# A change to a kernel

A Trainium2 kernel in raw Bass. Each change is traced through the code before it is run; then its result is given, and at the end why.

## The inputs

From the reference program:

~~~python
D_MODEL = 1024
BATCH = 1
SEQ = 512
DEPTH = 2
HEAD_DIM = 64
N_TOK_HEADS = 12
N_KV_HEADS = 3
GQA_GROUP = N_TOK_HEADS // N_KV_HEADS
N_MEM_HEADS = 4
N_MEM = 256
Q_W = N_TOK_HEADS * HEAD_DIM
KV_W = N_KV_HEADS * HEAD_DIM
QM_W = N_MEM_HEADS * HEAD_DIM
IN_W = Q_W + 2 * KV_W + QM_W
MIX_WIDTH = Q_W + QM_W
D_FF = -(-8 * D_MODEL // (3 * 256)) * 256
N_MIXERS = 3
BLOCK = 128
A_RADIUS = 128
C_GROUPS = ((128, 1), (512, 4), (2048, 16))
ROPE_THETA = 500000.0
ROPE_DIMS = HEAD_DIM // 4
AXIAL_THETA = 10000.0
GRID_W = 64
EPS = 1e-6
N_A = (DEPTH + 2) // N_MIXERS
N_B = (DEPTH + 1) // N_MIXERS
ATTN_SCALE = HEAD_DIM ** -0.5
DEPTH_2 = 1
RW_HEADS = 8
RW_HEAD_DIM = 64
RW_DIM = RW_HEADS * RW_HEAD_DIM
W_LORA = 64
A_LORA = 64
G_LORA = 128
GN_EPS = 64e-5
MLA_HEADS = 8
QK_NOPE = 64
QK_ROPE = 32
V_HEAD = 64
Q_LORA = 384
KV_LORA = 256
ROPE_THETA_2 = 10000.0
Q_BLOCK = 128
N_GROUPS = 4
EXPERTS_PER_GROUP = 8
N_EXPERTS = N_GROUPS * EXPERTS_PER_GROUP
TOP_K = 2
D_EXPERT = 256
def setup_inputs(seed=0):
    out = dict(first_inputs(seed))
    for name, value in second_inputs(seed + 1).items():
        if name != "x":
            out[name + "_2"] = value
    return out
def setup_inputs(seed=0):
    import zlib
    import numpy as np
    out = dict(_drawn_inputs(seed))
    spreads = {}
    factors = {'mem_norm_g': 2.865,
     'attn_sink': 8.0,
     'qk_norm_g': 7.762,
     'g_ffn_post': 2.87,
     'mix_norm_g_2': 5.446,
     'rw_w_up_2': 27.824,
     'rw_a0_2': 5.454,
     'rw_k_k_2': 24.824,
     'rw_k_a_2': 3.383,
     'rw_gn_w_2': 46.59,
     'rw_gn_b_2': 55.077,
     'mla_g_qa_2': 8.0,
     'mla_g_kva_2': 7.623,
     'ffn_norm_g_2': 14.521,
     'moe_b_group_2': 38.606,
     'moe_b_router_2': 44.701,
     'final_norm_g_2': 7.788}
    for name, (base, spread) in spreads.items():
        noise = np.random.default_rng([zlib.crc32(name.encode()), seed]).standard_normal(out[name].shape)
        drawn = base * np.exp(spread * noise) if base else spread * noise
        out[name] = __import__('jax').numpy.asarray(drawn.astype(out[name].dtype))
    for name, factor in factors.items():
        out[name] = (out[name] * factor).astype(out[name].dtype)
    return out
~~~

## The kernel

This version passes the check below. Parts that the changes do not touch are left out, as marked.

~~~python
from contextlib import ExitStack, nullcontext
import numpy as np
import concourse.bass as bass
from concourse import mybir
F32 = mybir.dt.float32
I32 = mybir.dt.int32
F32R = mybir.dt.float32r
U32 = mybir.dt.uint32
ALU = mybir.AluOpType
ACT = mybir.ActivationFunctionType
AX = mybir.AxisListType.X
P = 128
NT = 4
S = 512
# ... lines 15 to 21 left out
CONST = {}
def const_table():
    parts, at = [], [0]
    def put(name, a):
        a = np.asarray(a, np.float32)
        if a.ndim == 1:
            a = np.broadcast_to(a[None, :], (P, a.shape[0]))
        a = a.reshape(P, -1)
        CONST[name] = (at[0], at[0] + a.shape[1])
        at[0] += a.shape[1]
        parts.append(a)
    p = np.arange(P)
    s, t = p[:, None], p[None, :]
    put("ident", np.eye(P))
    put("bones", (s // 64 == t // 64))
    put("bmean", (s // 64 == t // 64) / 64.0)
    put("ident64", (s % 64 == np.arange(64)[None, :]))
    put("ones", np.ones((P, P)))
    put("triu", s < t)
    band = np.zeros((P, 384), np.float32)
    band[:, 0:128] = np.where(t >= s, 0.0, NEG)
    band[:, 256:384] = np.where(t <= s, 0.0, NEG)
    put("band", band)
# ... lines 45 to 55 stand in the diff
    def angles(pos, dims, theta):
        inv = (theta ** (-(np.arange(0, dims, 2, dtype=np.float32) / np.float32(dims)))).astype(np.float32)
        return pos.astype(np.float32)[..., None] * inv
    a = angles(tok, 16, 500000.0)
    put("cosp", np.cos(a))
    put("sinp", np.sin(a))
    a = np.stack([angles(tok // 64, 32, 10000.0), angles(tok % 64, 32, 10000.0)], 2)
    put("cosx", np.cos(a))
    put("sinx", np.sin(a))
    put("invf", (np.float32(10000.0) ** (-np.arange(0, 32, 2, dtype=np.float32) / np.float32(32))).astype(np.float32))
    put("iota", np.arange(128))
# ... lines 67 to 75 left out
class Count:
    def same(self, *a, **k):
# ... lines 78 to 80 left out
    dma_start = indirect_dma_start = wait_ge = then_inc = sem_inc = same
# ... lines 82 to 86 left out
    last = None
class Mark:
    counting = True
    def __init__(self, sem, by, step=1):
        self.sem, self.by, self.step, self.n, self.at = sem, by, step, 0, {}
    def up(self, *name):
        self.n += self.step
        self.at[name] = self.n
        self.by.last = (self.sem, self.n)
        return self.sem, self.step
    def __getitem__(self, name):
        name = name if isinstance(name, tuple) else (name,)
        return self.sem, (self.at.get(name, self.step) if Mark.counting else self.at[name])
def build(nc, I, out, hn_scr, y_scr, x_scr, consts):
    with ExitStack() as ctx:
        marks = []
        def mark(name, by, step=1):
            marks.append(Mark(ctx.enter_context(nc.semaphore(name)), by, step))
            return marks[-1]
        pe, vec, act, pool, queue = [Order() for _ in range(5)]
# ... lines 107 to 110 left out
        def place(name, col, n, dt=F32):
            assert 0 <= col and col + n <= AR_N, (name, col, n)
            if dt == F32:
                return arena[:, col:col + n]
            return nc.alloc_sbuf_tensor_at(name, [P, n], dt, offset=arena_at + 4 * col)[:, :]
# ... lines 116 to 121 left out
        X = i4(Xf)
# ... lines 123 to 126 left out
        C = place("C", top, NCONST)
        k_ = lambda n: C[:, CONST[n][0]:CONST[n][1]]
        ident = k_("ident")
        g0 = -(-(top + NCONST) // 8) * 8
        GC = place("GC", g0, 104)[:, 0:103]
        goff, o_ = {}, 0
# ... lines 133 to 137 left out
        st = place("st", st0, 900)
# ... lines 139 to 164 left out
        seat, freed = {}, [None] * 8
        class Turn:
            def __init__(self, ids):
                self.ids, self.n = list(ids), 0
        allb, mainb, sideb = Turn(range(8)), Turn(range(6)), Turn((6, 7))
        def bank(e, key, by, step, of=allb):
            b = of.ids[of.n % len(of.ids)]
            of.n += 1
            if freed[b] is not None:
                e.wait_ge(*freed[b][0][freed[b][1]])
            freed[b] = (by, step)
            seat[key if isinstance(key, tuple) else (key,)] = b
            return ps[b]
        held = lambda *key: ps[seat.get(key, 0) if Mark.counting else seat[key]]
        def mm(e, o, l, r, start, stop):
            return e.matmul(o, l, r, start=start, stop=stop, skip_group_check=True)
        def mm3(e, o, l, r, start, stop):
# ... lines 182 to 184 left out
        def tr(e, o, i):
            n = i.shape[0]
            return e.transpose(o, i, ident[0:n, 0:n])
        jobs = []
        def w3(ap, k0, k1, c0, c1):
            return ap[k0 * P:k1 * P, c0:c1].rearrange("(k p) n -> p k n", p=P)
        def slot_w(n, off=0, k=8):
            return lambda s: s[:, off:off + k * n].rearrange("p (k n) -> p k n", n=n)
        for l in range(2):
            jobs.append([(slot_w(512), w3(I["w_mem_kv"][l], 0, 8, 0, 512))])
            for c0, n in ((0, 512), (512, 512), (1024, 384)):
                jobs.append([(slot_w(n), w3(I["w_in"][l], 0, 8, c0, c0 + n))])
# ... lines 197 to 199 left out
                jobs.append([(slot_w(256), w3(I["w_gate_up"][l], 0, 8, 256 * c, 256 * c + 256)),
                             (slot_w(256, 2048), w3(I["w_gate_up"][l], 0, 8, 2816 + 256 * c, 3072 + 256 * c))])
            for k0, k1 in ((0, 8), (8, 16), (16, 22)):
# ... lines 203 to 209 stand in the diff
                jobs.append([(lambda s: s[0:64, 0:512], I["rw_w_up_2"][0]),
                             (lambda s: s[64:128, 0:512], I["rw_a_up_2"][0]),
                             (lambda s: s[:, 512:1024], I["rw_g_up_2"][0])])
# ... lines 213 to 216 left out
        for c0 in range(0, D, 256):
            jobs.append([(slot_w(256, 0, 4), w3(I["w_branch_rw_2"][0], 0, 4, c0, c0 + 256)),
                         (slot_w(256, 1024, 4), w3(I["w_branch_mla_2"][0], 0, 4, c0, c0 + 256))])
            jobs.append([(slot_w(256), w3(W2, 0, 8, 2464 + c0, 2720 + c0)),
                         (slot_w(256, 2048), w3(W2, 0, 8, 3488 + c0, 3744 + c0))])
        for h in range(2):
            jobs.append([(slot_w(512), w3(I["w_out_2"][0], 0, 8, 512 * h, 512 * h + 512))])
        MKV = lambda l: 23 * l
        QKVJ = lambda l, c: 23 * l + 1 + c
# ... lines 226 to 232 stand in the diff
        d_ring = [mark(f"slot{s}_in", queue, 16) for s in range(3)]
        d_row, d_xio, d_hn = mark("row_in", queue, 16), mark("x_kept", queue, 16), mark("hn_out", queue, 16)
        d_fill = mark("y_filled", queue, 16)
        slot_done = {}
        def slot(j):
            return SL[j % 3][0]
        def load(e, j):
            if j >= 3:
                m, step = slot_done.get(j - 3, (d_ring[0], j - 3))
# ... lines 242 to 258 left out
        NS = {tag: (small(4), small(4)) for tag in NORMS}
# ... lines 260 to 265 left out
        def g_root(e, ms, rs, wait, *name):
            e.wait_ge(*wait)
            e.tensor_tensor(rs, ms, nhalf[:, 0:1], ALU.pow).then_inc(*g_pow.up(*name))
        def v_norm_tile(e, tag, i):
            src, nt, D_, scr, g, dst = NORMS[tag]
            ms, rs = [a[:, i:i + 1] for a in NS[tag]]
            e.wait_ge(*a_norm[tag, i])
            e.tensor_scalar(ms, ms, eps6, None, ALU.add).then_inc(*v_norm.up(tag, "ms", i))
# ... lines 274 to 297 left out
        def a_split(e, hi, view, *name):
            e.wait_ge(*v_half[name])
            e.activation(view(hi[1]), view(hi[0]), ACT.Copy).then_inc(*a_half.up(*name))
# ... lines 301 to 336 left out
        def a_mkv_layer(e, l):
            if l:
                e.wait_ge(*v_post["dn", l - 1, "end"])
            for i in range(2):
                e.wait_ge(*p_mkv["mkv", l, i])
                bk = held("mkv", l, i)
                e.activation(KM[:, i, :], bk[:, 0:256], ACT.Copy).then_inc(*a_mkv.up("km", l, i))
                e.activation(VM[:, i, :], bk[:, 256:512], ACT.Copy).then_inc(*a_mkv.up("vm", l, i))
            for i in range(2):
                e.wait_ge(*p_mkv["kms", l, i, 0])
                e.activation(KMS[:, :, 0:2, i * P:(i + 1) * P], held("kms", l, i, 0).rearrange("p (v h q) -> p v h q", v=2, h=2),
                             ACT.Copy).then_inc(*a_mkv.up("kms", l, i, 0))
# ... lines 349 to 369 left out
        TM = place("TM", U0 + 9728, 1024)
        QST = place("QST", U0 + 9728, 4096, F32R).rearrange("p (b h t) -> p b h t", b=2, h=4)
        KST = place("KST", U0 + 13824, 2048, F32R).rearrange("p (b v t) -> p b v t", b=2, v=2)
        CHUNKS = ((0, 512), (512, 512), (1024, 384))
        on_act = lambda l, i, c: l == 1 or (4 * c + i) % 2 == 0
        moved = lambda l, i, c: (a_qkv if on_act(l, i, c) else v_qkv)["out", l, i, c]
        def p_qkv_bank(e, l, i, c):
            c0, n = CHUNKS[c]
# ... lines 378 to 400 left out
        def a_qkv_bank(e, l, i, c):
            c0, n = CHUNKS[c]
            e.wait_ge(*p_qkv["qkv", l, i, c])
            e.activation(QKV[:, i, c0:c0 + n], held("qkv", l, i, c)[:, 0:n], ACT.Copy).then_inc(*a_qkv.up("out", l, i, c))
        def v_qkv_bank(e, l, i, c):
            c0, n = CHUNKS[c]
            e.wait_ge(*p_qkv["qkv", l, i, c])
            e.tensor_copy(QKV[:, i, c0:c0 + n], held("qkv", l, i, c)[:, 0:n]).then_inc(*v_qkv.up("out", l, i, c))
        def v_rotate(e, m, dst1, dst2, x1, x2, c, s, t1, t2, *name):
            e.wait_ge(*vec.last)
            e.tensor_tensor(t1, x1, s, ALU.mult).then_inc(*m.up(*name, 1))
# ... lines 412 to 417 left out
            e.tensor_tensor(dst2, dst2, t1, ALU.add).then_inc(*m.up(*name))
# ... lines 419 to 429 left out
        def v_head_norm(e, i):
            H = QKV[:, i, 0:960].rearrange("p (h d) -> p h d", d=64)
            sq = PBf[:, 0:960].rearrange("p (h d) -> p h d", d=64)
            ms, rs = TM[:, 0:15], TM[:, 16:31]
# ... lines 434 to 437 left out
            e.tensor_reduce(ms, sq, AX, ALU.add).then_inc(*v_qkv.up("sum", i))
            e.wait_ge(*vec.last)
            e.tensor_scalar(ms, ms, 1 / 64.0, eps6, ALU.mult, ALU.add).then_inc(*v_qkv.up("mean", i))
            e.wait_ge(*a_qkv["root", i])
            e.reciprocal(rs, ms).then_inc(*v_qkv.up("rs", i))
            e.wait_ge(*vec.last)
            e.tensor_tensor(H, H, rs.unsqueeze(2).broadcast_to((P, 15, 64)), ALU.mult).then_inc(*v_qkv.up("h", i))
# ... lines 445 to 456 left out
        def a_head_root(e, i):
            ms = TM[:, 0:15]
            e.wait_ge(*v_qkv["mean", i])
            e.activation(ms, ms, ACT.Sqrt).then_inc(*a_qkv.up("root", i))
# ... lines 461 to 490 left out
        def p_scores(e, u):
            for h in range(4):
                by = (v_att, ("max", u["name"], h)) if u["mask"] is not None else (a_att, ("exp", u["name"], h))
                bk = bank(e, ("s", u["name"], h), *by)
                pairs = u["qk"](h)
# ... lines 496 to 606 left out
        def v_prepare(e, l, g, i):
            hl = HL[i % 2]
            c0 = 256 * g if g < 3 else 1152
# ... lines 610 to 720 left out
            e.tensor_tensor(HT[:, 4 * q:4 * q + 4, i * P:(i + 1) * P], k4(held(tag, "T", i, q)),
                            g[:, 4 * q:4 * q + 4].unsqueeze(2).broadcast_to((P, 4, P)), ALU.mult).then_inc(
                *v_post.up(*tag, "out", i, q))
        tile_of = lambda i: lambda ap: k3(ap)[:, :, i * P:(i + 1) * P]
        def v_post_step(e, tag, i):
# ... lines 726 to 744 left out
            if i < NT:
                e.wait_ge(*g_pow[(*tag, "x", i)])
                if i >= 2:
                    e.wait_ge(*p_post[(*tag, "T", i - 2, 1)])
# ... lines 749 to 807 left out
        def p_gate_up(e, l):
            hh = (k3(T16r), k3(HTr))
            for c in range(11):
# ... lines 811 to 815 left out
                for q in range(2):
                    for j in range(2):
                        bk = bank(e, ("gu", l, c, q, j), v_gu, ("t1" if j == 0 else "t2", l, c, q))
                        for k in range(8):
                            o_ = j * 2048 + k * 256 + q * P
# ... lines 821 to 918 left out
        ZH, ZL = both("ZH", U0 + 7168, 4096), both("ZL", U0 + 11264, 4096)
# ... lines 920 to 923 left out
        def p_columns(e):
            first = p_rows(e, 0)
            hh = (k3(ZH[1]), k3(ZL[1]))
            for s4, (c0, nc_) in enumerate(ZC):
# ... lines 928 to 930 left out
                for q in range(nc_):
                    c = c0 + q
                    bk = bank(e, ("z", c), a_z, ("zi", c), mainb)
                    for k in range(8):
                        if s4 == 0 and q == 0 and k % 2 == 0:
                            e.wait_ge(*a_half["zh", k // 2])
                        o_ = (k * nc_ + q) * P
# ... lines 938 to 979 left out
        def a_columns(e):
            first = a_rows(e, 0)
            for q in range(4):
                c = slice(1024 * q, 1024 * q + 1024)
                e.wait_ge(*v_half["zh", q])
                e.activation(ZH[1][:, c], ZH[0][:, c], ACT.Copy).then_inc(*a_half.up("zh", q))
            seen = 0
            for s4, (c0, nc_) in enumerate(ZC):
                for q in range(nc_):
# ... lines 989 to 997 left out
                    e.activation(ZI[:, c % 2, 1:513], held("z", c), ACT.Copy).then_inc(*a_z.up("zi", c))
# ... lines 999 to 1008 left out
        before_c = {c: [d for d in zorder[:x] if d % 2 == c % 2][-1] for x, c in enumerate(zorder) if x >= 2}
        p_rw, v_rw, a_rw, g_rw = [mark(n, o) for n, o in (
            ("rw_bank", pe), ("rw_step", vec), ("rw_moved", act), ("rw_mask", pool))]
        v4 = lambda ap: ap.rearrange("p (m n) -> p m n", m=4)
        i8 = lambda ap: ap.rearrange("p (i n) -> p i n", i=8)
        by_half = lambda ap, cc: ap.rearrange("p (m c n) -> p m c n", c=2, n=64)[:, :, cc, :]
        SETS = []
        for q, base_ in enumerate((place("SET0", 0, 2560), at("SET1", 7168, 2560))):
            SETS.append((v4(base_[:, 0:1024]), base_[:, 1024:1536], base_[:, 1536:2048], base_[:, 2048:2560], small(8)))
        y_, yc, q_ = [place(n, 2560 + 512 * q, 512) for q, n in enumerate(("yv", "yc", "yq"))]
        o_ = [9728]
# ... lines 1020 to 1033 stand in the diff
        wu, au, gu = misc[0:64, 0:512], misc[64:128, 0:512], misc[:, 512:1024]
        def item(it):
            hh, m = it // 4, it % 4
            return m, hh, slice(64 * hh, 64 * hh + 64)
        pairs = [(m, m + 4) for m in range(4)]
        def p_rows(e, j):
            D_ = SETS[j % 2]
            cs = slice(j * P, (j + 1) * P)
            loaded(e, MISCJ)
            e.wait_ge(*v_z["g"])
            bk = bank(e, ("w", j), a_rw, ("w", j), sideb)
            mm(e, bk, wu[:, cs], Z[0:64, 12, :], True, True).then_inc(*p_rw.up("w", j))
            bk = bank(e, ("a", j), a_rw, ("a", j), sideb)
            mm(e, bk, au[:, cs], Z[64:128, 12, :], True, True).then_inc(*p_rw.up("a", j))
# ... lines 1048 to 1053 left out
            mm(e, bk, k_("bones"), D_[3], True, True).then_inc(*p_rw.up("kk", j))
# ... lines 1055 to 1058 left out
            mm(e, bk, k_("bones"), T1, True, True).then_inc(*p_rw.up("bon", j))
            yield
        def a_rows(e, j):
# ... lines 1062 to 1065 left out
            e.activation(T0, held("w", j), ACT.Tanh, bias=w0h[:, js], scale=0.5).then_inc(*a_rw.up("w", j))
            e.wait_ge(*p_rw["a", j])
            e.activation(T4, held("a", j), ACT.Tanh, bias=a0h[:, js], scale=0.5).then_inc(*a_rw.up("a", j))
# ... lines 1069 to 1071 left out
            e.activation(T2, T1, ACT.Exp).then_inc(*a_rw.up("up", j))
            e.activation(T3, T1, ACT.Exp, scale=-1.0).then_inc(*a_rw.up("down", j))
            e.wait_ge(*v_rw["shift", j])
            e.activation(T0, T0, ACT.Exp).then_inc(*a_rw.up("e0", j))
# ... lines 1076 to 1079 left out
            e.activation(BON, BON, ACT.Sqrt).then_inc(*a_rw.up("kk", j))
            for _ in range(8):
                yield
        def v_rows(e, j):
            ARt, KH, BH, BON, Wc = SETS[j % 2]
# ... lines 1085 to 1087 left out
            e.wait_ge(*a_rw["w", j])
            e.tensor_scalar(T0, T0, C1, C1, ALU.mult, ALU.add).then_inc(*v_rw.up("w", j))
            e.wait_ge(*vec.last)
            e.tensor_tensor_scan(T1, k_("keep"), T0, 0.0, ALU.mult, ALU.add).then_inc(*v_rw.up("scan", j))
# ... lines 1092 to 1095 left out
            e.wait_ge(*a_rw["a", j])
# ... lines 1097 to 1106 left out
            e.wait_ge(*a_rw["kk", j])
# ... lines 1108 to 1111 left out
            e.wait_ge(*a_rw["e0", j])
            e.wait_ge(*vec.last)
            e.scalar_tensor_tensor(ARt[:, :, 0:128], v4(T0), -1.0, v4(T5), ALU.mult, ALU.mult).then_inc(*v_rw.up("at", j))
            yield
            e.tensor_tensor(ARt[:, :, 128:256], v4(T2), v4(r_), ALU.mult).then_inc(*v_rw.up("rt", j))
# ... lines 1117 to 1124 left out
            e.tensor_tensor(KH, T0, T3, ALU.mult).then_inc(*v_rw.up("kh", j))
            e.tensor_tensor(BH, T5, T3, ALU.mult).then_inc(*v_rw.up("bh", j))
# ... lines 1127 to 1130 left out
            e.wait_ge(*p_rw["bon", j])
            e.tensor_tensor(BON, held("bon", j), v_, ALU.mult).then_inc(*v_rw.up("ready", j))
        def p_gate(e, j, of):
# ... lines 1134 to 1140 stand in the diff
            e.wait_ge(*v_rw["sq", j])
            bk = bank(e, ("var", j), v_rw, ("var", j), sideb)
            mm(e, bk, k_("bmean"), q_, True, True).then_inc(*p_rw.up("var", j))
            for _ in range(4):
                yield
            if j < 3:
                p_gate(e, j, sideb)
            yield
        def a_group_norm(e, j):
# ... lines 1150 to 1152 left out
            e.activation(q_, q_, ACT.Sqrt).then_inc(*a_rw.up("dev", j))
            for _ in range(4):
                yield
        def v_group_norm(e, j):
# ... lines 1157 to 1159 left out
            e.tensor_tensor(yc, y_, held("mean", j), ALU.subtract).then_inc(*v_rw.up("yc", j))
# ... lines 1161 to 1167 left out
            e.wait_ge(*a_rw["dev", j])
# ... lines 1169 to 1177 left out
            e.tensor_tensor(yc, yc, BON, ALU.add).then_inc(*v_rw.up("yb", j))
            e.wait_ge(*p_rw["gate", j])
            e.wait_ge(*vec.last)
            e.tensor_tensor(Z[:, j, :], yc, held("gate", j), ALU.mult).then_inc(*v_rw.up("yr", j))
# ... lines 1182 to 1201 stand in the diff
                bk = bank(e, ("T", j, x), a_rw, ("T", j, x), mainb)
# ... lines 1203 to 1224 stand in the diff
            yield
            e.wait_ge(*p_rw["us", j])
            e.activation(AU[:, :, 64:128], i8(held("us", j)), ACT.Copy).then_inc(*a_rw.up("us", j))
            yield
        def v_front(e, j):
# ... lines 1230 to 1253 stand in the diff
            GM, Vt = GMS[j % 2], VT[j % 2]
            for lv, n in enumerate(LEVELS):
                x = lv % 2
# ... lines 1257 to 1293 stand in the diff
            t.then_inc(*p_rw.up("f", j))
# ... lines 1295 to 1322 stand in the diff
            for q in range(2):
                e.wait_ge(*p_rw["pp", j, q])
                e.activation(PP[:, 4 * q:4 * q + 4, :], v4(held("pp", j, q)), ACT.Copy).then_inc(*a_rw.up("pp", j, q))
            yield
            yield
# ... lines 1328 to 1390 stand in the diff
        def a_scan(e, j):
            for _ in range(7):
                yield
        def v_scan(e, j):
# ... lines 1395 to 1418 stand in the diff
                next(other, None)
            for _ in other:
                pass
        def recurrence(e, front, middle, scan, group_norm, rows):
            for _ in front(e, 0):
# ... lines 1424 to 1439 left out
        GX = both("GX", 0, 4096)
# ... lines 1441 to 1490 left out
        def a_latent(e, other):
# ... lines 1492 to 1494 left out
            for name, dst, n in (("cq", CQ, 384), ("ck", CK, 288)):
                for i in range(NT):
                    if i % 2 == 0:
                        e.wait_ge(*p_la[name, i])
                        e.activation(dst[:, i, :], held(name, i)[:, 0:n], ACT.Copy).then_inc(*a_la.up(name, i))
# ... lines 1500 to 1506 left out
            for i in range(NT):
                e.wait_ge(*p_la["qu", i, 0])
                e.activation(QS[:, i, 0:4, :], held("qu", i, 0)[:, 0:384].rearrange("p (h d) -> p h d", h=4),
                             ACT.Copy).then_inc(*a_la.up("qu", i, 0))
            for i in range(NT):
                for h in range(2):
                    e.wait_ge(*p_la["kv", i, h])
                    b4 = held("kv", i, h).rearrange("p (h d) -> p h d", h=4)
                    e.activation(KF[:, i, 4 * h:4 * h + 4, 0:64], b4[:, :, 0:64], ACT.Copy).then_inc(*a_la.up("k", i, h))
                    e.activation(VV[:, i, 4 * h:4 * h + 4, :], b4[:, :, 64:128], ACT.Copy).then_inc(*a_la.up("v", i, h))
            for q in range(4):
                a_split(e, GX, chunk(1024 * q), "gx", q)
            for g in range(2):
                for s, dst in ((0, QTh), (1, KTh)):
                    for h in (0, 2):
                        e.wait_ge(*p_la["hT", g, s, h])
                        e.activation(dst[0:96, h, :], held("hT", g, s, h)[0:96, :], ACT.Copy).then_inc(
                            *a_la.up("hT", g, s, h))
                a_attention(e, 2, order_of(2, g))
        def v_latent(e, other):
# ... lines 1527 to 1531 left out
            e.wait_ge(*a_rw["e0", 3])
# ... lines 1533 to 1538 left out
            e.tensor_scalar(nn, ang, float(1 / (2 * np.pi)), None, ALU.mult).then_inc(*mk)
# ... lines 1540 to 1557 left out
            e.tensor_scalar(nn, nn, -1.0, float(np.pi / 2), ALU.mult, ALU.add).then_inc(*mk)
# ... lines 1559 to 1583 left out
            e.tensor_copy(KF[:, :, :, 64:96], CK[:, :, 256:288].unsqueeze(2).broadcast_to((P, 4, 8, 32))).then_inc(*v_la.up("kf"))
# ... lines 1585 to 1596 left out
        def p_branches(e):
            hh = (k3(GX[1]), k3(HTr))
            e.wait_ge(*v_rw["yr", 3])
            e.wait_ge(*v_att["o", (2, 1, 3)])
            for q in range(4):
# ... lines 1602 to 1614 left out
                for c in range(2):
                    for br in range(2):
                        bk = bank(e, ("ga", q, c, br), a_ga, ("tanh", q, c, br))
                        for k in range(8):
                            o_ = br * 2048 + k * 256 + c * P
# ... lines 1620 to 1662 left out
        def v_hn_turn(e, i):
            fng = gcol("ffn_norm_g_2")
            for q in range(2):
                e.wait_ge(*p_ou["hn", i, q])
                e.tensor_tensor(HT[:, 4 * q:4 * q + 4, i * P:(i + 1) * P], k4(held("hn", i, q)),
                                fng[:, 4 * q:4 * q + 4].unsqueeze(2).broadcast_to((P, 4, P)), ALU.mult).then_inc(
# ... lines 1669 to 1689 left out
        def v_out_stage(e):
# ... lines 1691 to 1693 left out
            for h in range(2):
                if h == 0:
                    v_take(e, OUTJ(1), 4096)
                for i in range(NT):
                    xs = X[:, i, 512 * h:512 * h + 512]
# ... lines 1699 to 1791 left out
            e.tensor_tensor(MM_[:, i, :], OH[:, 0, i, :], OH[:, 1, i, :], ALU.add).then_inc(*v_ro.up("both", i))
# ... lines 1793 to 1813 left out
        def v_router(e):
# ... lines 1815 to 1822 left out
            two = lambda ap: ap.unsqueeze(1).broadcast_to((P, 2, 4, 32))
# ... lines 1824 to 1968 left out
        def v_expert_x(e, n):
            for hf in range(2):
                e.wait_ge(*p_mo["xT", n, hf])
                e.tensor_tensor(XTm[n % 2][:, 4 * hf:4 * hf + 4, :], k4(held("xT", n, hf)),
                                fg[:, 4 * hf:4 * hf + 4].unsqueeze(2).broadcast_to((P, 4, P)), ALU.mult).then_inc(
# ... lines 1974 to 2010 left out
        def a_expert_down(e, n):
            e.wait_ge(*p_mo["aT", n])
            e.activation(AT_[n % 2], held("aT", n)[:, 0:256].rearrange("p (k t) -> p k t", k=2), ACT.Copy).then_inc(
# ... lines 2014 to 2017 left out
            e.activation(YB[n % 2][:, 0:512], held("y", n, 0), ACT.Copy).then_inc(*a_mo.up("y", n, 0))
# ... lines 2019 to 2052 left out
                    e.sem_inc(m.sem, m.at.get(("last",), 0) - m.at["first",])
# ... lines 2054 to 2139 left out
        def tensor(e):
# ... lines 2141 to 2145 left out
            for l in range(2):
# ... lines 2147 to 2154 left out
                p_attention(e, l, order_of(l))
                p_wo(e, l)
                p_gate_up(e, l)
# ... lines 2158 to 2164 stand in the diff
            p_out(e)
            p_router(e)
            experts(e, (p_mo,), x=p_expert_x, up=p_expert_up, down=p_expert_down)
# ... lines 2168 to 2303 left out
~~~

## The check

Each version is built for the chip and then run in the instruction-level simulator with its race detector on. The run must end, and the outputs must be finite and agree with the reference within bounds. A version can fail by a data race, a semaphore race, a deadlock, NaN or inf, wrong values, a read of memory that it has not written, or a refusal by the build. The simulator fills memory that was never written with NaN and refuses most reads of bytes that still belong to an earlier tile.

## Change 1, to the kernel above

~~~diff
--- before.py
+++ after.py
@@ -45,11 +45,10 @@
     causal = np.zeros((P, 512), np.float32)
     causal[:, 384:] = np.where(t <= s, 0.0, NEG)
     put("causal", causal)
-    same = s // 64 == t // 64
-    strict, incl = same & (t > s), same & (t >= s)
-    put("mgram", np.concatenate([strict, incl, strict, incl], 1))
-    up = lambda n: (s // (2 * n) == t // (2 * n)) & (s % (2 * n) < n) & (t % (2 * n) >= n)
-    put("low1", up(1).T)
+    sc, tc = s % 64, t[:, 0:64]
+    put("mgram", np.concatenate([tc > sc, tc >= sc, tc > sc, tc >= sc], 1))
+    up = lambda n: (sc // (2 * n) == tc // (2 * n)) & (sc % (2 * n) < n) & (tc % (2 * n) >= n)
+    put("low1", (sc // 2 == tc // 2) & (sc > tc))
     for n in (1, 2, 4, 8, 16, 32):
         put(f"up{n}", up(n))
     tok = np.arange(S).reshape(NT, P).T
@@ -203,7 +202,7 @@
                 for h in range(2):
                     jobs.append([(slot_w(512, 0, k1 - k0), w3(I["w_down"][l], k0, k1, 512 * h, 512 * h + 512))])
         W2 = I["w_in_2"][0]
-        for c0, n in ((1536, 256), (0, 512), (0, 0), (512, 512), (1024, 512)):
+        for c0, n in ((1536, 256), (0, 512), (512, 512), (1024, 512), (0, 0)):
             if n:
                 jobs.append([(slot_w(n), w3(W2, 0, 8, c0, c0 + n))])
             else:
@@ -226,7 +225,7 @@
         WOJ = lambda l, h: 23 * l + 4 + h
         GUJ = lambda l, c: 23 * l + 6 + c
         DNJ = lambda l, n: 23 * l + 17 + n
-        ZJ, MISCJ, CQJ, CKJ, QUJ, KVJ = (46, 47, 49, 50), 48, 51, 52, 53, 54
+        ZJ, MISCJ, CQJ, CKJ, QUJ, KVJ = (46, 47, 48, 49), 50, 51, 52, 53, 54
         BRJ, GTJ, OUTJ = (lambda q: 55 + 2 * q), (lambda q: 56 + 2 * q), (lambda h: 63 + h)
         d_const, d_mem, d_gain, d_x, d_small = [mark(n, queue, 16) for n in (
             "const_in", "mem_in", "gains_in", "x_in", "small_in")]
@@ -1020,14 +1019,16 @@
         def buf(name, n):
             o_[0] += n
             return at(name, o_[0] - n, n)
-        Vt0, Kt, Bt = [v4(buf(n, 512)) for n in ("Vt", "Kt", "Bt")]
-        VT = [Vt0, v4(place("Vt1", 9216, 512))]
-        GMS = [i8(buf("GM0", 4096)), i8(place("GM1", 16384, 4096))]
-        XX, AU = i8(buf("XX", 2048)), i8(buf("AU", 1024))
-        LM = [i8(buf(f"LM{x}", 1024)) for x in range(2)]
-        T1b, PP, Q2 = i8(buf("T1b", 1024)), i8(buf("PP", 1024)), v4(buf("Q2", 512))
+        VT = [v4(buf(f"Vt{x}", 512)) for x in range(2)]
+        GMS = [i8(buf(f"GM{x}", 2048)) for x in range(2)]
+        Kt, Bt, Q2 = [v4(buf(n, 512)) for n in ("Kt", "Bt", "Q2")]
+        XX, AU, PP, T1b = [i8(buf(n, c)) for n, c in (("XX", 1024), ("AU", 1024), ("PP", 1024), ("T1b", 512))]
+        LM = [i8(buf(f"LM{x}", 512)) for x in range(2)]
         Fm, Ec, Sst = buf("Fm", 512), buf("Ec", 512), buf("Sst", 512)
+        o_[0] = 24576
         T0, T1, T2, T3, T4, T5 = [buf(f"T{x}", 512) for x in range(6)]
+        LOW, HIGH = slice(0, 64), slice(64, 128)
+        SIDES = (LOW, HIGH)
         C1 = -0.5 * float(np.exp(-0.5))
         LEVELS = (2, 4, 8, 16, 32)
         misc = slot(MISCJ)
@@ -1134,7 +1135,7 @@
             bk = bank(e, ("gate", j), v_rw, ("yr", j), of)
             mm(e, bk, gu[:, j * P:(j + 1) * P], Z[:, 13, :], True, True).then_inc(*p_rw.up("gate", j))
         def p_group_norm(e, j):
-            e.wait_ge(*v_rw["y", j])
+            e.wait_ge(*v_rw["y", j, 1])
             bk = bank(e, ("mean", j), v_rw, ("yc", j), sideb)
             mm(e, bk, k_("bmean"), y_, True, True).then_inc(*p_rw.up("mean", j))
             yield
@@ -1182,20 +1183,25 @@
         def p_front(e, j):
             ARt, KH, BH, BON, Wc = SETS[j % 2]
             GM, Vt, v_ = GMS[j % 2], VT[j % 2], Z[:, 8 + j, :]
+            of_chunk = lambda ap, m, cc: ap[:, m * P + 64 * cc:m * P + 64 * cc + 64]
             e.wait_ge(*v_rw["ready", j])
-            for two in pairs:
-                bks = [bank(e, ("gm", j, it), v_rw, ("gm", j, it), mainb) for it in two]
-                for x, L in ((0, BH), (256, KH)):
-                    for it, bk in zip(two, bks):
-                        m, hh, hs = item(it)
-                        t = mm(e, bk[:, x:x + 256], L[hs, m * P:(m + 1) * P], ARt[hs, m, :], True, True)
-                t.then_inc(*p_rw.up("gm", j, two[0]))
+            for mp in range(2):
+                bks = [bank(e, ("gm", j, mp, hh), v_rw, ("gm", j, mp, hh), mainb) for hh in range(2)]
+                for m in (2 * mp, 2 * mp + 1):
+                    for x, L in ((0, BH), (128, KH)):
+                        for cc, cr in enumerate(SIDES):
+                            for hh, hs in enumerate(SIDES):
+                                o0 = m % 2 * 256 + x
+                                t = mm(e, bks[hh][cr, o0:o0 + 128].rearrange("p (x n) -> p x n", x=2), of_chunk(L, m, cc)[hs],
+                                       ARt[hs, m, :].rearrange("p (x c n) -> p x c n", x=2, c=2)[:, :, cc, :], True, True)
+                t.then_inc(*p_rw.up("gm", j, mp))
                 yield
-            bks = [bank(e, ("low", j, q), v_rw, ("low", j, q), mainb) for q in range(2)]
-            for two in pairs:
-                for q, it in enumerate(two):
-                    m, hh, hs = item(it)
-                    t = mm(e, bks[q][:, m * P:(m + 1) * P], ARt[hs, m, 0:128], BH[hs, m * P:(m + 1) * P], True, True)
+            bks = [bank(e, ("low", j, hh), v_rw, ("low", j, hh), mainb) for hh in range(2)]
+            for m in range(4):
+                for cc, cr in enumerate(SIDES):
+                    for hh, hs in enumerate(SIDES):
+                        t = mm(e, bks[hh][cr, m * 64:m * 64 + 64], ARt[hs, m, 64 * cc:64 * cc + 64], of_chunk(BH, m, cc)[hs],
+                               True, True)
             t.then_inc(*p_rw.up("low", j))
             for x, src in enumerate((lambda m: v_[:, m * P:(m + 1) * P], lambda m: KH[:, m * P:(m + 1) * P],
                                      lambda m: BH[:, m * P:(m + 1) * P], lambda m: ARt[:, m, 0:128])):
@@ -1203,22 +1209,26 @@
                 for m in range(4):
                     t = tr(e, bk[:, m * P:(m + 1) * P], src(m))
                 t.then_inc(*p_rw.up("T", j, x))
-            yield
+                if x % 2:
+                    yield
             bk = bank(e, ("us", j), a_rw, ("us", j), mainb)
-            e.wait_ge(*v_rw["gm", j, 7])
+            e.wait_ge(*v_rw["gm", j, 1, 1])
             e.wait_ge(*a_rw["T", j, 0])
             for it in range(8):
                 m, hh, hs = item(it)
-                t = mm(e, bk[:, it * 64:it * 64 + 64], GM[:, it, 256:384], Vt[:, m, hs], True, True)
+                for cr in SIDES:
+                    t = mm(e, bk[cr, it * 64:it * 64 + 64], GM[cr, it, 128:192], Vt[cr, m, hs], True, True)
             t.then_inc(*p_rw.up("us", j))
             yield
         def a_front(e, j):
-            for _ in range(4):
-                yield
+            yield
+            yield
             halves_of = lambda ap: ap.rearrange("p (m h n) -> p m h n", m=4, h=2)
             for x, dst in enumerate((VT[j % 2], Kt, Bt)):
                 e.wait_ge(*p_rw["T", j, x])
                 e.activation(dst, v4(held("T", j, x)), ACT.Copy).then_inc(*a_rw.up("T", j, x))
+                if x == 1:
+                    yield
             e.wait_ge(*p_rw["T", j, 3])
             e.activation(AU.rearrange("p (h m) n -> p m h n", h=2)[:, :, :, 0:64], halves_of(held("T", j, 3)), ACT.Copy).then_inc(
                 *a_rw.up("T", j, 3))
@@ -1230,24 +1240,28 @@
             GM = GMS[j % 2]
             if j > 1:
                 e.wait_ge(*p_rw["y", j - 2])
-            for two in pairs:
-                e.wait_ge(*p_rw["gm", j, two[0]])
-                for it in two:
-                    e.tensor_tensor(GM[:, it, :], held("gm", j, it), k_("mgram"), ALU.mult).then_inc(*v_rw.up("gm", j, it))
+            for mp in range(2):
+                e.wait_ge(*p_rw["gm", j, mp])
+                for hh in range(2):
+                    e.tensor_tensor(GM[:, 4 * hh + 2 * mp:4 * hh + 2 * mp + 2, :],
+                                    held("gm", j, mp, hh).rearrange("p (i n) -> p i n", i=2),
+                                    k_("mgram").unsqueeze(1).broadcast_to((P, 2, 256)), ALU.mult).then_inc(
+                        *v_rw.up("gm", j, mp, hh))
                 yield
-            bc = lambda n: k_(n).unsqueeze(1).broadcast_to((P, 4, P))
             e.wait_ge(*p_rw["low", j])
             if j:
                 e.wait_ge(*p_rw["pp", j - 1, 1])
-            for q in range(2):
-                xs, xt = XX[:, 4 * q:4 * q + 4, 0:128], XX[:, 4 * q:4 * q + 4, 128:256]
-                e.tensor_tensor(xs, v4(held("low", j, q)), bc("low1"), ALU.mult).then_inc(*v_rw.up("low", j, q))
-                if q == 0:
-                    e.wait_ge(*v_rw["gm", j, 7])
-                e.tensor_tensor(xt, GM[:, 4 * q:4 * q + 4, 0:128], bc("up1"), ALU.mult).then_inc(*v_rw.up("up", j, q))
-                e.wait_ge(*vec.last)
-                e.tensor_tensor(xs, xs, bc("ident"), ALU.add).then_inc(*v_rw.up("xs", j, q))
-                e.tensor_tensor(xt, xt, bc("ident"), ALU.add).then_inc(*v_rw.up("x0", j, q))
+            for hh in range(2):
+                e.tensor_tensor(XX[:, 4 * hh:4 * hh + 4, 0:64], held("low", j, hh)[:, 0:256].rearrange("p (m n) -> p m n", m=4),
+                                k_("low1").unsqueeze(1).broadcast_to((P, 4, 64)), ALU.mult).then_inc(*v_rw.up("low", j, hh))
+            e.wait_ge(*v_rw["gm", j, 1, 1])
+            e.tensor_tensor(XX[:, :, 64:128], GM[:, :, 0:64], k_("up1").unsqueeze(1).broadcast_to((P, 8, 64)), ALU.mult).then_inc(
+                *v_rw.up("up", j))
+            yield
+            e.wait_ge(*vec.last)
+            e.tensor_tensor(XX.rearrange("p i (x n) -> p i x n", x=2), XX.rearrange("p i (x n) -> p i x n", x=2),
+                            k_("ident64").unsqueeze(1).unsqueeze(1).broadcast_to((P, 8, 2, 64)), ALU.add).then_inc(
+                *v_rw.up("x0", j))
             yield
             yield
         def p_middle(e, j):
@@ -1257,37 +1271,39 @@
                 e.wait_ge(*g_rw["lm", j, lv])
                 for q in range(2):
                     bk = bank(e, ("t1", j, lv, q), a_rw, ("t1", j, lv, q), mainb)
-                    e.wait_ge(*(v_rw["x", j, lv - 1, 2 * q + 1] if lv else v_rw["x0", j, q]))
+                    e.wait_ge(*(v_rw["x", j, lv - 1, q] if lv else v_rw["x0", j]))
                     for r in range(4):
                         it = 4 * q + r
-                        t = mm(e, bk[:, r * P:(r + 1) * P], LM[x][:, it, :], XX[:, it, 0:128], True, True)
+                        for cr in SIDES:
+                            t = mm(e, bk[cr, r * 64:r * 64 + 64], LM[x][cr, it, :], XX[cr, it, 0:64], True, True)
                     t.then_inc(*p_rw.up("t1", j, lv, q))
                     yield
-                for q in range(4):
+                for q in range(2):
                     bk = bank(e, ("x", j, lv, q), v_rw, ("x", j, lv, q), mainb)
-                    e.wait_ge(*a_rw["t1", j, lv, q // 2])
-                    for r in range(2):
-                        it = 2 * q + r
+                    e.wait_ge(*a_rw["t1", j, lv, q])
+                    for r in range(4):
+                        it = 4 * q + r
                         if n < 32:
-                            mm(e, bk[:, r * 256:r * 256 + 128], XX[:, it, 128:256], T1b[:, it, :], True, True)
-                        t = mm(e, bk[:, r * 256 + 128:r * 256 + 256], T1b[:, it, :], XX[:, it, 128:256], True, True)
+                            for cr in SIDES:
+                                mm(e, bk[cr, r * P:r * P + 64], XX[cr, it, 64:128], T1b[cr, it, :], True, True)
+                        for cr in SIDES:
+                            t = mm(e, bk[cr, r * P + 64:r * P + 128], T1b[cr, it, :], XX[cr, it, 64:128], True, True)
                     t.then_inc(*p_rw.up("x", j, lv, q))
-                    if q % 2:
-                        yield
+                    yield
             e.wait_ge(*a_rw["us", j])
             for q in range(2):
                 bk = bank(e, ("pp", j, q), a_rw, ("pp", j, q), mainb)
-                e.wait_ge(*v_rw["x", j, 4, 2 * q + 1])
+                e.wait_ge(*v_rw["x", j, 4, q])
                 for r in range(4):
                     it = 4 * q + r
-                    t = mm(e, bk[:, r * P:r * P + 128], XX[:, it, 128:256], AU[:, it, :], True, True)
+                    for cr in SIDES:
+                        t = mm(e, bk[cr, r * P:r * P + 128], XX[cr, it, 64:128], AU[cr, it, :], True, True)
                 t.then_inc(*p_rw.up("pp", j, q))
             yield
-            rows_of = (slice(0, 64), slice(64, 128))
             fb = [bank(e, ("f", j, cc), v_rw, ("f", j, cc), mainb) for cc in range(2)]
             e.wait_ge(*a_rw["pp", j, 1])
             for two in pairs:
-                for cc, cr in enumerate(rows_of):
+                for cc, cr in enumerate(SIDES):
                     for it in two:
                         m, hh, hs = item(it)
                         t = mm(e, fb[cc][hs, m * 64:m * 64 + 64], PP[cr, it, 0:64], Bt[cr, m, hs], True, True)
@@ -1295,28 +1311,39 @@
             yield
             eb_ = [bank(e, ("e", j, cc), v_rw, ("e", j, cc), mainb) for cc in range(2)]
             for two in pairs:
-                for cc, cr in enumerate(rows_of):
+                for cc, cr in enumerate(SIDES):
                     for it in two:
                         m, hh, hs = item(it)
                         mm(e, eb_[cc][hs, m * 64:m * 64 + 64], Bt[cr, m, hs], PP[cr, it, 64:128], True, False)
-                for cc, cr in enumerate(rows_of):
+                for cc, cr in enumerate(SIDES):
                     for it in two:
                         m, hh, hs = item(it)
                         t = mm(e, eb_[cc][hs, m * 64:m * 64 + 64], Kt[cr, m, hs], Vt[cr, m, hs], False, True)
             t.then_inc(*p_rw.up("e", j))
-            bk = bank(e, ("q2", j), v_rw, ("q2", j), mainb)
+            qb = [bank(e, ("q2", j, cc), v_rw, ("q2", j, cc), mainb) for cc in range(2)]
             for two in pairs:
-                for it in two:
-                    m, hh, hs = item(it)
-                    t = mm(e, bk[hs, m * P:(m + 1) * P], PP[:, it, 0:64], GM[:, it, 128:256], True, True)
+                for cc, cr in enumerate(SIDES):
+                    for it in two:
+                        m, hh, hs = item(it)
+                        t = mm(e, qb[cc][hs, m * 64:m * 64 + 64], PP[cr, it, 0:64], GM[cr, it, 64:128], True, True)
             t.then_inc(*p_rw.up("q2", j))
+            yb = [bank(e, ("y", j, cc), v_rw, ("y", j, cc), sideb) for cc in range(2)]
+            for two in pairs:
+                for cc, cr in enumerate(SIDES):
+                    for it in two:
+                        m, hh, hs = item(it)
+                        mm(e, yb[cc][hs, m * 64:m * 64 + 64], PP[cr, it, 64:128], GM[cr, it, 64:128], m == 0, False)
+                for cc, cr in enumerate(SIDES):
+                    for it in two:
+                        m, hh, hs = item(it)
+                        mm(e, yb[cc][hs, m * 64:m * 64 + 64], Vt[cr, m, hs], GM[cr, it, 192:256], False, False)
             yield
         def a_middle(e, j):
             for lv in range(5):
                 for q in range(2):
                     e.wait_ge(*p_rw["t1", j, lv, q])
-                    e.activation(T1b[:, 4 * q:4 * q + 4, :], v4(held("t1", j, lv, q)), ACT.Copy).then_inc(
-                        *a_rw.up("t1", j, lv, q))
+                    e.activation(T1b[:, 4 * q:4 * q + 4, :], held("t1", j, lv, q)[:, 0:256].rearrange("p (i n) -> p i n", i=4),
+                                 ACT.Copy).then_inc(*a_rw.up("t1", j, lv, q))
                     yield
                 yield
                 yield
@@ -1328,63 +1355,57 @@
             yield
         def v_middle(e, j):
             ARt, KH, BH, BON, Wc = SETS[j % 2]
+            m4 = lambda ap: ap[:, 0:256].rearrange("p (m n) -> p m n", m=4)
             for lv, n in enumerate(LEVELS):
                 yield
                 yield
-                for q in range(4):
-                    a0_ = 0 if n < 32 else 128
-                    xs = XX[:, 2 * q:2 * q + 2, a0_:256]
+                for q in range(2):
+                    a0_ = 0 if n < 32 else 64
+                    xs = XX[:, 4 * q:4 * q + 4, a0_:128]
                     e.wait_ge(*p_rw["x", j, lv, q])
-                    if q == 0:
-                        e.wait_ge(*vec.last)
-                    e.tensor_tensor(xs, xs, held("x", j, lv, q).rearrange("p (i n) -> p i n", i=2)[:, :, a0_:256],
-                                    ALU.add).then_inc(*v_rw.up("x", j, lv, q))
-                    if q % 2:
-                        yield
+                    e.wait_ge(*(v_rw["x", j, lv - 1, q] if lv else v_rw["x0", j]))
+                    e.tensor_tensor(xs, xs, v4(held("x", j, lv, q))[:, :, a0_:128], ALU.add).then_inc(*v_rw.up("x", j, lv, q))
+                    yield
             yield
             e.wait_ge(*p_rw["f", j])
             for cc in range(2):
-                e.tensor_tensor(by_half(Fm, cc), held("f", j, cc)[:, 0:256].rearrange("p (m n) -> p m n", m=4),
-                                k_("ident64").unsqueeze(1).broadcast_to((P, 4, 64)), ALU.add).then_inc(*v_rw.up("f", j, cc))
+                e.tensor_tensor(by_half(Fm, cc), m4(held("f", j, cc)), k_("ident64").unsqueeze(1).broadcast_to((P, 4, 64)),
+                                ALU.add).then_inc(*v_rw.up("f", j, cc))
             yield
             e.wait_ge(*p_rw["e", j])
             for cc in range(2):
-                e.tensor_tensor(by_half(Ec, cc), held("e", j, cc)[:, 0:256].rearrange("p (m n) -> p m n", m=4),
+                e.tensor_tensor(by_half(Ec, cc), m4(held("e", j, cc)),
                                 Wc.rearrange("p (m c) -> p m c", c=2)[:, :, cc:cc + 1].broadcast_to((P, 4, 64)),
                                 ALU.mult).then_inc(*v_rw.up("e", j, cc))
             e.wait_ge(*vec.last)
             e.tensor_copy(Sst[:, 64:128], Ec[:, 0:64]).then_inc(*v_rw.up("st", j, 0))
             e.wait_ge(*p_rw["q2", j])
-            e.tensor_tensor(Q2, v4(held("q2", j)), ARt[:, :, 128:256], ALU.add).then_inc(*v_rw.up("q2", j))
+            for cc, cr in enumerate(SIDES):
+                e.tensor_tensor(Q2[:, :, cr], m4(held("q2", j, cc)), ARt[:, :, 128 + 64 * cc:192 + 64 * cc], ALU.add).then_inc(
+                    *v_rw.up("q2", j, cc))
             yield
         def p_scan(e, j):
-            GM, Vt = GMS[j % 2], VT[j % 2]
+            of = mainb
             if j == 3:
                 p_gate(e, j, mainb)
+                of = Turn([b for b in range(6) if b != seat["gate", j]])
             for c in range(1, 7):
-                bk = bank(e, ("st", j, c), v_rw, ("st", j, c), sideb if j == 3 else mainb)
+                bk = bank(e, ("st", j, c), v_rw, ("st", j, c), of)
                 e.wait_ge(*v_rw["st", j, c - 1])
                 for hh in range(2):
                     hs = slice(64 * hh, 64 * hh + 64)
                     t = mm(e, bk[hs, 0:64], Fm[hs, c * 64:c * 64 + 64], Sst[hs, c * 64:c * 64 + 64], True, True)
                 t.then_inc(*p_rw.up("st", j, c))
                 yield
-            bk = bank(e, ("y", j), v_rw, ("y", j), mainb)
             e.wait_ge(*v_rw["st", j, 6])
+            e.wait_ge(*v_rw["q2", j, 1])
             for two in pairs:
-                m = two[0]
-                ms = slice(m * P, (m + 1) * P)
-                for it in two:
-                    mm(e, bk[item(it)[2], ms], PP[:, it, 64:128], GM[:, it, 128:256], True, False)
-                for it in two:
-                    hs = item(it)[2]
-                    t = mm(e, bk[hs, ms], Vt[:, m, hs], GM[:, it, 384:512], False, True)
-                for cc in range(2):
-                    c = 2 * m + cc
+                for cc, cr in enumerate(SIDES):
                     for it in two:
-                        hs = item(it)[2]
+                        m, hh, hs = item(it)
+                        c = 2 * m + cc
                         if c:
-                            t = mm(e, bk[hs, c * 64:c * 64 + 64], Sst[hs, c * 64:c * 64 + 64], Q2[hs, m, cc * 64:cc * 64 + 64],
+                            t = mm(e, held("y", j, cc)[hs, m * 64:m * 64 + 64], Sst[hs, c * 64:c * 64 + 64], Q2[hs, m, cr],
                                    False, True)
             t.then_inc(*p_rw.up("y", j))
             yield
@@ -1395,24 +1416,26 @@
             Wc = SETS[j % 2][4]
             for c in range(1, 7):
                 e.wait_ge(*p_rw["st", j, c])
-                e.wait_ge(*vec.last)
+                e.wait_ge(*v_rw["st", j, c - 1])
                 e.scalar_tensor_tensor(Sst[:, c * 64 + 64:c * 64 + 128], held("st", j, c)[:, 0:64], Wc[:, c:c + 1],
                                        Ec[:, c * 64:c * 64 + 64], ALU.mult, ALU.add).then_inc(*v_rw.up("st", j, c))
                 yield
             e.wait_ge(*p_rw["y", j])
-            e.tensor_copy(y_, held("y", j)).then_inc(*v_rw.up("y", j))
+            for cc in range(2):
+                e.tensor_copy(by_half(y_, cc), held("y", j, cc)[:, 0:256].rearrange("p (m n) -> p m n", m=4)).then_inc(
+                    *v_rw.up("y", j, cc))
             yield
         def g_masks(e, j):
             GM = GMS[j % 2]
             for lv, n in enumerate(LEVELS):
                 x = lv % 2
                 if lv == 0:
-                    e.wait_ge(*v_rw["gm", j, 7])
+                    e.wait_ge(*v_rw["gm", j, 1, 1])
                 if lv >= 2:
                     e.wait_ge(*p_rw["t1", j, lv - 2, 1])
                 elif j:
                     e.wait_ge(*p_rw["t1", j - 1, 4 if lv == 0 else 3, 1])
-                e.tensor_tensor(LM[x], GM[:, :, 0:128], k_(f"up{n}").unsqueeze(1).broadcast_to((P, 8, P)),
+                e.tensor_tensor(LM[x], GM[:, :, 0:64], k_(f"up{n}").unsqueeze(1).broadcast_to((P, 8, 64)),
                                 ALU.mult).then_inc(*g_rw.up("lm", j, lv))
         def together(main, other):
             for _ in main:
@@ -2158,7 +2181,7 @@
                 p_down(e, l)
             p_columns(e)
             recurrence(e, p_front, p_middle, p_scan, p_group_norm, p_rows)
-            slot_done[MISCJ] = slot_done[MISCJ + 2] = (p_rw, ("y", 3))
+            slot_done[MISCJ] = (p_rw, ("gate", 3))
             allb.n = seat["gate", 3] + 1
             p_latent(e, p_group_norm(e, 3))
             p_branches(e)
~~~

### Trace

1. The diff, in order.
- Constants: `mgram` becomes 256 columns; `low1` and the `up{n}` tables become 64.
- Jobs: the misc weights move from third to fifth. `ZJ` is (46,47,48,49) and `MISCJ` 50.
- Buffers: `GMS`, `XX`, `T1b`, `LM` are resized and, like `VT`, re-laid out; `Vt1` and `GM1` leave their absolute places.
- `p_group_norm` waits on `("y", j, 1)`.
- `p_front`, `a_front`, `v_front`: 64-row blocks and new bank keys.
- `p_middle`, `a_middle`, `v_middle`: 64-wide blocks, two `q2` banks, two `y` banks from `sideb`.
- Scan: `st` banks for j=3 in a new `Turn`; `y` only adds the state term.
- `g_masks` narrows, and `slot_done` changes to `("gate", 3)`.

2. Constants. `sc` is (128,1) and `tc` is (1,64), so `tc > sc` is (128,64) and `mgram` is 256 wide. The old `up(1).T` demanded an equal pair, the row odd and the column even; `(sc // 2 == tc // 2) & (sc > tc)` is the same set. `ident64` already exists at 64 columns. Shapes agree.

3. Space. From 9728: `VT` to 10752, `GMS` to 14848, `Kt`, `Bt`, `Q2` to 16384, `XX` 17408, `AU` 18432, `PP` 19456, `T1b` 19968, `LM` 20992, `Fm`, `Ec`, `Sst` 22528. `o_[0] = 24576` puts `T0` where the old sums put it, ending at 27648. Nothing grows past the old extent. `ZH` (7168..11264) and `ZL` (11264..15360) lie beneath. Are they still being read when `GM` is written? The writes follow `p_rw["gm", ...]`, which the PE queue reaches after the column matmuls; the Trainium skill's tensor page says matmuls start and complete in program order. Closed.

4. Ring slots. Slots are `j % 3`: 46→1, 47→2, 48→0, 49→1, 50→2. Job 50 needs 47 released, so the first row group must not ask for `loaded(e, MISCJ)` before the second column group is finished. Where `p_columns` advances `first` is left out. Job 53 reuses slot 2 and waits for `("gate", 3)`: `gu` is read last by `p_gate(e, 3, mainb)`, while `wu` and `au` are read by earlier row groups on the same queue. The old `y 3` release for two jobs is no longer needed for `Vt1` or `GM1`, which now sit in the `U0` buffers. Order holds on the printed lines.

5. Gram blocks. With mp=0, m=0, cc=1, hh=1: `bks[1][64:128, 0:128]`, stationary `BH[64:128, 64:128]`, moving `ARt[64:128, 0, ...]` as (2,64) at c=1. Output columns are [B·at, B·rt], then [K·at, K·rt] at 128. `GM` item `4*hh+2*mp` gets 256 columns. Readers use 64:128 for B·rt, 128:192 for K·at and 192:256 for K·rt, all matching. Is one bank and quadrant written by two row tiles? Bank hh takes only rows `hs`; in `us`, row tile `cr` writes partitions `cr`. Different quadrants, so no collision of that kind.

6. `v_front`. `low` writes 0:64 and `up` writes 64:128 of `XX`; then `e.wait_ge(*vec.last)` precedes the identity add. A scan step may have been traced between them, but it increments the same `v_rw` semaphore later, and VectorE is strict FIFO, so the wait still covers `up`. Overwriting `XX` waits for `pp j-1, 1`.

7. Middle. At lv=0, q=1, items 4..7: `t1` waits on `x0`, fills 256 columns, `a_middle` copies 256 columns into `T1b`, and `x` waits on `a_rw["t1", j, 0, 1]`. At lv=4, n=32, columns r*128..+64 stay unwritten, and `a0_ = 64` skips them in the read. The vector add waits on its own previous level's `("x", j, lv - 1, q)`. `f`, `e` and `q2` each keep one row tile per bank, with cc selecting the bank.

8. Accumulation in `y`. For it=0 and it=4, m is 0, so `start` fires once per 64-partition half in each cc bank. The PSUM page says a start clears bits over the whole bank for the written quadrants, so m=1..3 find clear bits and overwrite, then `Vt` adds. The scan adds c=1..7; c=0 gets no later matmul and no stop flag. That page says the last flag has no observable effect. Suspicion: does a later start clear bits in banks 6 or 7? Only another `sideb` allocation could, and it first waits on `v_rw["y", j, cc]`. Sums hold.

9. Could that wait itself deadlock? Banks 6 and 7 are occupied from the last segment of `p_middle` until `v_scan` copies `y`. If PE code between those points asked for `sideb`, it would wait on a copy that needs a later PE increment. `p_middle` yields 20+3=23 times, so the allocation falls after 22 advances of its companion. `p_group_norm` uses six; the yields of `p_rows` and the pairing in `recurrence` are left out. The front companion allocates only from `mainb`. No printed line makes the bad order. Before `yb`, `q2` is already signalled, so VectorE can finish its middle and release the older side banks.

10. Main bank rotation, taking scan beside front: st1=a, gm=b,c, st2=d, gm=e,f, st3=a, low=b,c, T0=d, T1=e, st4=f, T2=a, T3=b, st5=c, us=d. Each reuse waits on a consumer placed earlier in its engine's stream. For j=3, `Turn` leaves out `seat["gate", j]`, so the held gate bank is not reached by `st`. No cycle appears.

11. Yields of front: PE 2+2+1=5, VectorE 2+1+2=5. ScalarE's shown yields, 2+1+1+1, match.

12. State and output. `Sst` c waits on `("st", j, c - 1)`, and `st 0` follows `Ec` by `vec.last`. `Q2` halves are both covered by `("q2", j, 1)`. `by_half(y_, cc)` restores column order 128m+64cc, and `p_group_norm` waits on the second copy.

13. Weighing: arithmetic, masks, row tiles and waits agree throughout. The riskiest new access is the long hold of `y` in banks 6 and 7; the `freed` wait on `("y", j, cc)` keeps its contents safe, while the remaining risk is a stall from left-out interleaving, or from the later misc load. The forecast is a pass, with deadlock as the main alternative.

Verdict before the run: it passes the check (chance of passing: 75 in 100).

### Result

The version failed with a data race.

~~~text
PsumBankConflict: PSUM bank conflict (core 0): DVE READ(ps5) and the earlier Activation READ(ps5) both use PSUM bank 5, partitions 0-31, and nothing orders them: the earlier instruction is Activation instruction #644 and engine DVE is only synchronized with Activation instructions through #641.
Prior Instruction I-16950 : ACT Activation wait:S[rw_bank]>=101 out=[dt.float32@arena_set+42248:[[53200, 128], [128, 8], [1, 64]]] in=[dt.float32@ps5_set:[[512, 128], [1, 512]], 0, 1, 0] func=ActivationFunctionType.Copy  update:S[rw_moved]++1
Current Instruction I-14293 : DVE TensorCopy out=[dt.float32@arena_set+2624:[[53200, 128], [128, 4], [1, 64]]] in=[dt.float32@ps5_set:[[512, 128], [1, 256]]]  update:S[rw_step]++1
~~~

## Trying a fix

The later instruction, DVE's TensorCopy, writes arena column 2624 = 2560 + 64, so it is `v_scan`'s copy for cc=1. It reads `ps5`, although `yb` was seated in `sideb`, banks 6 and 7. The earlier one, Activation #644, matches the `us` copy into `AU`; bank 5 is legitimately its own. `seat` is one dictionary for all marks, and `held` returns its last entry. The change's three-part key `("y", j, cc)` equals the experts' key, printed in `held("y", n, 0)`; the n, 1 twin is likely. Likely PE is traced before VectorE, so the expert seat has replaced the scan's. The old `("y", j)` could not clash. A repair needs a distinct bank key at its allocation and both `held` reads. Mark names are per semaphore and stay; no other new printed key clashes.

~~~diff
--- before.py
+++ after.py
@@ -1328,5 +1328,5 @@
                         t = mm(e, qb[cc][hs, m * 64:m * 64 + 64], PP[cr, it, 0:64], GM[cr, it, 64:128], True, True)
             t.then_inc(*p_rw.up("q2", j))
-            yb = [bank(e, ("y", j, cc), v_rw, ("y", j, cc), sideb) for cc in range(2)]
+            yb = [bank(e, ("ysum", j, cc), v_rw, ("y", j, cc), sideb) for cc in range(2)]
             for two in pairs:
                 for cc, cr in enumerate(SIDES):
@@ -1406,5 +1406,5 @@
                         c = 2 * m + cc
                         if c:
-                            t = mm(e, held("y", j, cc)[hs, m * 64:m * 64 + 64], Sst[hs, c * 64:c * 64 + 64], Q2[hs, m, cr],
+                            t = mm(e, held("ysum", j, cc)[hs, m * 64:m * 64 + 64], Sst[hs, c * 64:c * 64 + 64], Q2[hs, m, cr],
                                    False, True)
             t.then_inc(*p_rw.up("y", j))
@@ -1423,5 +1423,5 @@
             e.wait_ge(*p_rw["y", j])
             for cc in range(2):
-                e.tensor_copy(by_half(y_, cc), held("y", j, cc)[:, 0:256].rearrange("p (m n) -> p m n", m=4)).then_inc(
+                e.tensor_copy(by_half(y_, cc), held("ysum", j, cc)[:, 0:256].rearrange("p (m n) -> p m n", m=4)).then_inc(
                     *v_rw.up("y", j, cc))
             yield
~~~

With the key `ysum`, the copies read the two side banks that the matmuls filled, and `p_rw["y", j]` orders them. The expert seats are untouched. No wait, count or buffer changes, so the patch adds no deadlock. What the first fault may hide is a wrong value in the new blocks, or a hazard in the last scan, the latent part or the ring slots, whose lines are partly left out. That leaves a moderate risk. Chance of passing: 85 in 100.

The patched version passed the check.

The run confirms the renamed bank key for all four values of j, and the scan's result agrees with the reference; the patched version was not run on a chip. The patch cures the fault and gives up nothing of the change. That PE is traced before VectorE, and that a second expert key exists, were guesses at left-out lines. `seat[...] = b` still overwrites silently; a refusal of repeated keys there would be another place to mend.

## Why change 1 failed

The rule is in the code: a key of `seat` must stay unique for as long as any engine's stream still looks it up. `bank` overwrites an equal key without complaint, and `v_scan` takes whatever was stored last. PE's own lookup in `p_scan` precedes the experts, so its matmuls used the right banks. Before the change, the two-part key protected these lines.

A chip would be harmed (not run there): `y_` receives another bank's data, and the Trainium skill's PSUM page says overlapping ScalarE and VectorE reads of one bank and quadrant raise `PSUM_COLLISION`.

The trace in hindsight. Step 1 noted "new bank keys", but no step compared them with the other keys in `seat`. Step 12 then took the copy in `v_scan` to read the bank that `p_middle` filled. Step 8 is right that the sums hold on the PE side.

Two printed lines pointed to the clash: `seat[key if isinstance(key, tuple) else (key,)] = b` and the expert lookup in `a_expert_down`, whose key has the same form once `cc` is added. That the expert seats are stored before `v_scan` looks its key up rests on left-out lines; the read of `ps5` and the pass after the rename alone bear it out.

Step 13 is false where it says the `freed` wait on `("y", j, cc)` "keeps its contents safe". That mark is raised by a copy out of another bank, so it does not show that bank 6 or 7 was read. Step 9 leans on the same premise when it speaks of the time "until `v_scan` copies `y`".

Deadlock was named as the main alternative. The patched version keeps the long hold of banks 6 and 7 and passes. The counts in steps 3, 9 and 11 are right.

To carry over. When a change lengthens or renames a key of a shared lookup such as `seat`, compare the new tuple with every other `bank` and `held` key in the kernel, later stages included. Where one engine's stream is built after another's, the last store is what it reads.
